# A change to a kernel

A Trainium2 kernel in raw Bass. Each change is traced through the code before it is run; then its result is given, and at the end why.

## The inputs

From the reference program:

~~~python
D_MODEL = 1024
BATCH = 1
SEQ = 256
DEPTH = 1
HEAD_DIM = 64
DSA_HEADS = 16
DSA_KV_DIM = 64
IDX_HEADS = 8
IDX_DIM = 32
DSA_TOPK = 256
NSA_HEADS = 16
NSA_KV_HEADS = 2
NSA_GROUP = NSA_HEADS // NSA_KV_HEADS
CMP_BLOCK = 32
CMP_STRIDE = 16
SEL_BLOCK = 64
SEL_TOPN = 4
WINDOW = 512
SSD_INNER = 2 * D_MODEL
SSD_HEAD_DIM = 64
SSD_HEADS = SSD_INNER // SSD_HEAD_DIM
SSD_GROUPS = 4
SSD_HPG = SSD_HEADS // SSD_GROUPS
SSD_STATE = 128
SSD_CONV_DIM = SSD_INNER + 2 * SSD_GROUPS * SSD_STATE
CONV_WIDTH = 4
SSD_CHUNK = 128
D_FF = 4 * D_MODEL
Q_BLOCK = 128
EPS = 1e-6
NEG = -1e30
IN_SPLITS = (DSA_HEADS * HEAD_DIM, DSA_KV_DIM, DSA_KV_DIM, IDX_HEADS * IDX_DIM, IDX_DIM, IDX_HEADS,
             NSA_HEADS * HEAD_DIM, 6 * NSA_KV_HEADS * HEAD_DIM, 3 * NSA_HEADS,
             SSD_INNER, SSD_CONV_DIM, SSD_HEADS, 3 * D_MODEL)
D_IN = sum(IN_SPLITS)
DEPTH_2 = 2
EPS_RMS = 1e-6
EPS_LN = 1e-5
W_CONV = D_MODEL
CONV_K = 31
W_POOL = D_MODEL
POOL_WINDOWS = (2, 4, 8, 16)
def setup_inputs(seed=0):
    out = dict(first_inputs(seed))
    for name, value in second_inputs(seed + 1).items():
        if name != "x":
            out[name + "_2"] = value
    return out
def setup_inputs(seed=0):
    import zlib
    import numpy as np
    out = dict(_drawn_inputs(seed))
    spreads = {}
    factors = {'dsa_q_norm': 8.0,
     'dsa_k_norm': 8.0,
     'nsa_q_norm': 8.0,
     'nsa_k_norm': 8.0,
     'nsa_cmp_pos': 8.0,
     'ssd_conv_b': 3.809,
     'ssd_d': 6.833,
     'ssd_norm_g': 5.202,
     'norm2_g': 3.207,
     'norm_even_2': 7.798,
     'conv_a_b_2': 61.642,
     'ln_a_g_2': 64.0,
     'ln_a_b_2': 64.0,
     'pool_b_2': 31.372,
     'pool_scale_2': 2.826,
     'norm_odd_2': 39.04,
     'conv_c_b_2': 36.08,
     'b_rg_2': 195.674,
     'b_ig_2': 64.0,
     'final_norm_2': 23.088}
    for name, (base, spread) in spreads.items():
        noise = np.random.default_rng([zlib.crc32(name.encode()), seed]).standard_normal(out[name].shape)
        drawn = base * np.exp(spread * noise) if base else spread * noise
        out[name] = jnp.asarray(drawn.astype(out[name].dtype))
    for name, factor in factors.items():
        out[name] = (out[name] * factor).astype(out[name].dtype)
    return out
~~~

## The kernel

This version passes the check below. Parts that the changes do not touch are left out, as marked.

~~~python
from contextlib import ExitStack
import concourse.bass as bass
from concourse import mybir
F32 = mybir.dt.float32
F32R = mybir.dt.float32r
ALU = mybir.AluOpType
ACT = mybir.ActivationFunctionType
AX = mybir.AxisListType
P = 128
S = 256
NT = S // P
D = 1024
KD = D // P
HD = 64
NEG = -1e30
MARK = -3e38
TOPK = 64
SCALE = HD ** -0.5
N_CMP = 15
SSD_H = 32
FFC = 4 * D // P
LRU_H = 12
CONV_K = 31
WINDOWS = (2, 4, 8, 16)
RING = 5
HIS = 3
AHEAD = 2
TOK = 408
TOK_IW, TOK_NG, TOK_DT, TOK_DV, TOK_VS, TOK_VW = 0, 8, 56, 88, 152, 280
COLUMNS = [("norm1", 8), ("dq_g", 1), ("dk_g", 1), ("nq_g", 1), ("nk_g", 3), ("cmp_pos", 64),
           ("ssd_cw", 96), ("ssd_cb", 24), ("ssd_d", 16), ("ssd_g", 16), ("norm2", 8),
           ("even_g", 8), ("even_cw", 248), ("even_cb", 8), ("ln_g", 8), ("ln_b", 8), ("pool_b", 8),
           ("pool_s", 8), ("odd_g", 8), ("odd_cw", 48), ("odd_cb", 12), ("b_rg", 12), ("b_ig", 12),
           ("lam", 12), ("final_g", 8)]
AT, _n = {}, 0
for _name, _w in COLUMNS:
    AT[_name] = _n
    _n += _w
NCOLS = _n
PHASES = [("iq", 2, 8), ("ik", 1, 8), ("dk", 1, 8), ("kc", 1, 8), ("vc", 1, 8), ("ks", 1, 8), ("kw", 1, 8),
          ("dq", 8, 8), ("nq", 8, 8), ("xbc", 24, 8), ("sz", 16, 8), ("mg", 24, 8),
          ("br_dsa", 8, 8), ("br_nsa", 8, 8), ("br_ssd", 8, 16), ("w_out", 8, 8),
          ("ff1", 32, 8), ("ff2", 8, 32), ("val_glu", 16, 8), ("b_val", 8, 8), ("b_gate", 8, 8),
          ("a_gate", 8, 8), ("pool", 8, 2), ("even_yb", 8, 8), ("even_ya", 8, 8), ("xr", 12, 8), ("gate", 12, 8),
          ("odd_out", 8, 12)]
ON_VECTOR = {"br_dsa", "br_nsa", "br_ssd", "w_out", "ff1", "ff2", "even_yb", "even_ya", "xr", "odd_out"}
TWICE = {"xbc", "sz", "a_gate", "b_gate", "gate", "pool"}
LATE_TAG = {"iq": "h0u", "ik": "h0u", "dk": "h0u", "kc": "h0u", "vc": "h0u", "ks": "h0u", "kw": "h0u", "val_glu": "h2u"}
HEAD = [("job", "iq", 0), ("job", "iq", 1), ("job", "ik", 0), ("job", "dk", 0), ("job", "kc", 0), ("job", "vc", 0),
        ("job", "ks", 0), ("job", "kw", 0)]
LATE = HEAD + [("job", "val_glu", j) for j in range(6)]
GAIN = {"h0u": "norm1", "y": "ssd_g", "h1": "norm2", "h2u": "even_g", "h3u": "odd_g"}
ADDED_BY = {"h1": "w_out", "h2u": "ff2", "h3u": "even_ya", "yb": "pool"}
HF_ROUND = {0: 0, 2: 1, 3: 2, 4: 3}
PLAIN = {"b_val", "pool"}
XT, HH, HL, DQ, NQ, SZ, XB, MGA, MGB, XD = 0, 8, 16, 24, 32, 40, 56, 80, 88, 96
KCP, DK, KC, VC, KS, KW = 40, 44, 45, 46, 47, 48
WTOK, HF0 = 56, 69
WCMP = 80
RL, IDX = 96, 100
IQ, IKZ = 112, 114
XW, HST = 112, 116
HF = 116
FFH, FFL, FFR, FFS = 24, 56, 88, 92
UB, VA, TA, AC, GA, GB, BV, DP, YA, YB, YAL, YBL, SQ = 24, 33, 41, 49, 57, 65, 73, 82, 90, 98, 106, 33, 114
XC, U2, WG, H3L, GG, LA, W1, H3H, LYH, LYL = 24, 36, 48, 84, 60, 72, 96, 108, 36, 72
ARENA = 124
def schedule():
    out = []
    jobs = {name: [("job", name, i) for i in range(n)] for name, n, _ in PHASES}
    def squared(q, projections, tag=None):
        for c, job in enumerate(projections):
            if tag and c >= 1:
                out.append(("lo", tag, c - 1))
            out.extend([job, ("nsq", q, c)])
            if tag:
                out.append(("split", tag, c))
            if c >= 1:
                out.append(("nsum", q, c - 1))
        if tag:
            out.append(("lo", tag, 7))
    out += [("spin", 12), ("fills", 0)]
    for c in range(8):
        if c < 4:
            out += [("nsq", 0, c), ("split", "h0u", c), ("nsum", 0, c), ("lo", "h0u", c)]
        else:
            out += [("split", "h0u", c), ("lo", "h0u", c)]
    out += [("spin", 10)] + [("nsq", 0, c) for c in range(4, 8)]
    for n, job in enumerate(HEAD):
# ... lines 90 to 106 left out
    for n, job in enumerate(jobs["dq"] + jobs["nq"]):
# ... lines 108 to 129 left out
    for i in range(16 + 4):
# ... lines 131 to 134 left out
        if 8 <= i - 4 < 16:
            for c in (2 * (i - 12), 2 * (i - 12) + 1):
                group += [("ysum", c), ("lo", "y", c)]
        if 8 <= i - 3 < 16:
            for c in (2 * (i - 11), 2 * (i - 11) + 1):
# ... lines 140 to 150 left out
    for n, job in enumerate(wide):
# ... lines 152 to 158 left out
        want = (n + 1) * len(filler) // (len(wide) - 2)
        while at < min(want, len(filler)):
            out += filler[at]
            at += 1
# ... lines 163 to 169 left out
    for c in range(8):
        out += [("mgr", c), jobs["br_ssd"][c], ("split", "mix", c)]
    squared(1, jobs["w_out"], "h1")
    for j in range(34):
        if j < 32:
# ... lines 175 to 180 left out
        if j >= 2:
            out.append(("split", "ff", j - 2))
    squared(2, jobs["ff2"], "h2u")
    out.append(("pads",))
# ... lines 185 to 193 left out
    for n, job in enumerate(order):
# ... lines 195 to 227 left out
    for c in range(8):
        out += ([even_yb[4 + c // 2]] if c % 2 == 0 else []) + [("lnout", c)]
        if c >= 3:
            out.append(("split", "ya", c - 3))
    out += [("split", "ya", c) for c in range(5, 8)]
    squared(3, jobs["even_ya"], "h3u")
    for j in range(12):
        out.append(jobs["xr"][j])
# ... lines 236 to 248 left out
    for j in range(12):
# ... lines 250 to 262 left out
        if j >= 3:
            out.append(("split", "ly", j - 3))
    out += [("scanout", 10), ("scanout", 11)] + [("split", "ly", c) for c in range(9, 12)]
    squared(4, jobs["odd_out"])
    out += [("nsum", 4, 7), ("norm", 4)] + [("hf", 4, c) for c in range(8)] + [("store",)]
    at, splits = 0, {}
# ... lines 269 to 280 left out
    assert len(set(out)) == len(out)
    return out
def psum_tenants(steps):
    turns = {"proj": [], "score": [], "turn": [], "pv": [], "mean": []}
    where = {}
    def add(group, key, readers):
        where[key] = (group, len(turns[group]))
        turns[group].append(readers)
    for s in steps:
# ... lines 290 to 317 left out
        elif k == "lnv":
            add("mean", s, "A")
    return where, turns
def program(nc, x_t, w_stream, w_tok, w_cmp, w_rgi, cols, rows, out):
    steps = schedule()
# ... lines 323 to 331 left out
    n_units = at // 8
    assert at % 8 == 0 and w_stream.shape[0] == n_units
    milestone, used, filled_at = 0, {}, {}
    for s in order:
        for b in range(first[s], first[s] + blocks[s]):
            if b % 8 == 7 or b == first[s] + blocks[s] - 1:
                milestone += 1
            if b % 8 == 7:
                used[b // 8] = milestone
        filled_at[s] = milestone
    with ExitStack() as ctx:
        def sb(name, shape):
            return ctx.enter_context(nc.sbuf_tensor(name, shape, F32))
        def psum(name, shape):
            return ctx.enter_context(nc.psum_tensor(name, shape, F32))
        sems = {}
        def sem(name):
            if name not in sems:
                sems[name] = ctx.enter_context(nc.semaphore(name))
            return sems[name]
        def under(name, shape, back):
            return nc.alloc_sbuf_tensor_at(name, shape, F32R, offset=nc.sbuf_base - back)
        arena = sb("arena", [P, ARENA, S])
        arena_r = [under(f"arena_r{c}", [P, 4, S], (ARENA - c) * S * 4) for c in range(0, ARENA, 4)]
        ring = sb("ring", [P, RING, 8, P])
        ring_lo = under("ring_lo", [P, RING, 8, P], RING * 8 * P * 4)
        ring_hi = ctx.enter_context(nc.sbuf_tensor("ring_hi", [P, HIS, 8, P], F32R))
        par = sb("par", [P, NCOLS])
        row = sb("row", [P, 2 * SSD_H])
        tok = sb("tok", [P, NT, TOK])
        sbuf_s = sb("sbuf_s", [P, 4, 512])
        sbuf_t = sb("sbuf_t", [P, 2, 512])
        th = sb("th", [P, 3, S])
        sqb = sb("sqb", [P, 2, S])
        root = sb("root", [P, 2, S])
        rinv = sb("rinv", [P, S])
        kk_d = sb("kk_d", [P, 2, S])
        kk_s = sb("kk_s", [P, 2, 2, S])
        kk_w = sb("kk_w", [P, 2, 2, S])
        kk_c = sb("kk_c", [P, 2, 2, 32])
        kcr = sb("kcr", [P, 2, 2, 32])
        vcl = sb("vcl", [P, 4, P])
        pc = arena[:, RL:RL + 2, :].rearrange("p c s -> p (c s)").rearrange("p (h n) -> p h n", n=32)
        ec = arena[:, RL + 2, :].rearrange("p (h n) -> p h n", n=16)
        rq = sb("rq", [P, 64])
        nrq = sb("nrq", [P, 64])
        pct = arena[:, IQ:IQ + 4, :].rearrange("p (t c) s -> p t (c s)", t=NT)
        bmt = kk_d[:, :, :].rearrange("p a s -> p (a s)").rearrange("p (g n) -> p g n", g=4)
        cbt = kk_s[:, :, :, :].rearrange("p t a s -> p t (a s)")
# ... lines 381 to 394 left out
        ea = sb("ea", [P, 32])
        ac = sb("ac", [P, 96])
        dec = sb("dec", [P, 32])
        half = sb("half", [P, 172])
        m8 = sb("m8", [P, 8])
        srow = sb("srow", [P, 4, 8])
        crow = row[:, 0:48].rearrange("p (r h) -> p r h", r=3)
        wtmp = kk_w[:, :, :, :].rearrange("p a b s -> p a (b s)")[:, :, 0:272]
        bank = {"proj": [psum(f"p_proj{i}", [P, 512]) for i in range(3)],
                "score": [psum(f"p_score{i}", [P, 512]) for i in range(2)],
                "turn": [psum("p_turn", [P, 512])]}
        bank["pv"] = [psum("p_pv", [P, 512])]
        bank["mean"] = [psum("p_mean", [P, 512])]
        xth = bank["mean"][0][:, 0:S]
        rin = bank["mean"][0][:, S:2 * S]
        filled = {g: sem(f"{g}_filled") for g in turns}
        gate_reads = [sum("D" in r for r in turns["proj"][:where[s][1] + 1]) for s in steps
                      if s[0] == "job" and s[1] in ("sz", "a_gate", "b_gate", "gate")]
        read = {(g, e): sem(f"{g}_read_{'act' if e == 'A' else 'dve'}") for g in turns for e in "AD"}
        w_in = [sem(f"w_in{i}") for i in range(RING)]
        def A(c, n=1):
            return arena[:, c, :] if n == 1 else arena[:, c:c + n, :]
        def R(c):
            return arena_r[c // 4][:, c % 4, :]
        def flat(c, n):
            return arena[:, c:c + n, :].rearrange("p c s -> p (c s)")
        wtok = flat(WTOK, 13)[:, 0:8 * TOK].rearrange("p (k n) -> p k n", k=8)
        wcmp = flat(WCMP, 8).rearrange("p (v m e) -> p v m e", v=2, m=16)
        kcp = flat(KCP, 4)[:, 0:2 * 32 * N_CMP].rearrange("p (v m g n) -> p v m g n", v=2, m=16, g=2)
        ikz = arena[:, IKZ:IKZ + 4, :]
        xd = [flat(XD + 8 * t, 8) for t in range(NT)]
        xw, hst = flat(XW, 4), flat(HST, 8)
        ub = flat(UB, 9)[:, 0:8 * (S + 30)].rearrange("p (c s) -> p c s", c=8)
        wrgi = flat(WG, 12).rearrange("p (h m n) -> p h m n", h=12, m=2)
        bv = flat(BV, 9)[:, 0:8 * (S + 16)].rearrange("p (c s) -> p c s", c=8)
        def col(name, i=0):
            return par[:, AT[name] + i:AT[name] + i + 1]
        def gate_of(j):
            if j < 16:
                return A((MGA if j < 8 else MGB) + j % 8)
            return [kk_w[:, 0, 0, :], kk_w[:, 0, 1, :], kk_w[:, 1, 0, :], kk_w[:, 1, 1, :],
                    caus[:, 0, :], caus[:, 1, :], sqb[:, 1, :], root[:, 1, :]][j - 16]
        def ln_gate(c):
            return (bank["score"] + bank["turn"] + bank["pv"])[c % 4][:, 0:S]
        def lru_sum(h):
            at = (bank["turn"] + bank["pv"] + bank["score"])[h // 2 % 4]
            return at[:, S * (h % 2):S * (h % 2) + S]
        def slot(key):
            g, n = where[key]
            return bank[g][n % slots[g]][:, 0:256 if g == "mean" else 512]
        def turn(key):
            return where[key][1]
        def readers_done(eng, key):
            g, n = where[key]
            prev = n - slots[g]
            if prev >= 0:
                for e in turns[g][prev]:
                    eng.wait_ge(read[g, e], sum(e in r for r in turns[g][:prev + 1]))
        def was_read(eng, key, reader="A"):
            g, n = where[key]
            eng.wait_ge(read[g, reader], sum(reader in r for r in turns[g][:n + 1]))
        parts = {"h0u": (lambda c: A(XT + c), lambda c: R(DQ + c), lambda c: R(NQ + c), None, "G"),
                 "y": (lambda c: A(XB + c), lambda c: R(SZ + c), lambda c: R(XB + c), None, "G"),
                 "h1": (lambda c: A(XT + c), lambda c: R(XD + c), lambda c: R(XD + 8 + c), None, "G"),
                 "h2u": (lambda c: A(XT + c), lambda c: R(YA + c), lambda c: R(YAL + c), None, "G"),
                 "h3u": (lambda c: A(XT + c), lambda c: R(HH + c), lambda c: R(HL + c), None, "G"),
                 "h0": (lambda c: A(HF0 + c), lambda c: R(HH + c), lambda c: R(HL + c), "hf_ready", "P"),
                 "h2": (lambda c: A(HF + c), lambda c: R(HH + c), lambda c: R(HL + c), "hf_ready", "P"),
                 "h3": (lambda c: A(HF + c), lambda c: R(H3H + c), lambda c: R(H3L + c), "hf_ready", "P"),
                 "dsa": (lambda c: A(DQ + c), lambda c: R(HH + c), lambda c: R(DQ + c), None, "DP"),
                 "nsa": (lambda c: A(NQ + c), lambda c: R(HL + c), lambda c: R(NQ + c), None, "D"),
                 "mix": (lambda c: A(MGA + c), lambda c: R(HH + c), lambda c: R(HL + c), "mixf_ready", "P"),
                 "ff": (lambda c: A(FFS + c % 4), lambda c: R(FFH + c), lambda c: R(FFL + c), "ffs_ready", "D"),
                 "ya": (lambda c: A(SQ + c), lambda c: R(YA + c), lambda c: R(YAL + c), "yaf_ready", "P"),
                 "yb": (lambda c: A(GB + c), lambda c: R(YB + c), lambda c: R(YBL + c), "ybf_ready", "P"),
                 "ly": (lambda c: A(GG + c), lambda c: R(LYH + c), lambda c: R(LYL + c), "lyf_ready", "P")}
        def source_count(tag, c):
            return c + 1 + (8 * HF_ROUND[int(tag[1])] if tag[0] == "h" else 0)
        split_units = [s[1] for s in steps if s[0] == "wsplit"]
        hi_slot = {u: n % HIS for n, u in enumerate(split_units)}
        hi_before = {u: split_units[n - HIS] if n >= HIS else None for n, u in enumerate(split_units)}
        hi_turn = {u: n + 1 for n, u in enumerate(split_units)}
        unit_of = {}
        for s in order:
            for b in range(first[s], first[s] + blocks[s]):
                unit_of.setdefault(b // 8, s[1])
        def on_gpsimd(u):
            if unit_of[u] in ("br_dsa", "dq", "nq", "val_glu", "b_gate", "a_gate", "even_yb", "xr", "gate"):
                return True
            if unit_of[u] in ("xbc",):
                return hi_turn[u] % 3 > 0
            return hi_turn[u] % 2 == 0
        lo_turn = {}
        for side in (True, False):
            for n, u in enumerate([u for u in split_units if on_gpsimd(u) == side]):
                lo_turn[u] = n + 1
        def remainder(eng, u):
            eng.wait_ge(sem("w_hi_ready"), hi_turn[u])
            return eng.tensor_tensor(ring_lo[:, u % RING, :, :].rearrange("p k n -> p (k n)"),
                                     ring[:, u % RING, :, :].rearrange("p k n -> p (k n)"),
                                     ring_hi[:, hi_slot[u], :, :].rearrange("p k n -> p (k n)").bitcast(F32),
                                     ALU.subtract)
        def part_remainder(eng, tag, c):
            src, hi, lo, _, _ = parts[tag]
            eng.wait_ge(sem(f"hi_{tag}"), c + 1)
            return eng.tensor_tensor(lo(c), src(c), hi(c).bitcast(F32), ALU.subtract)
        qn = [(A(DK), S, 52), (A(KS), S, 54), (A(KW), S, 55),
              (kcr[:, 0, :, :].rearrange("p g n -> p (g n)"), 64, 53)]
        def soft(i):
            if i < 16:
                return i // 8, i % 8, kk_d[:, :, :], DQ, dmask, TOK_DV, None
            u, kind = (i - 16) // 2, (i - 16) % 2
            t, c = u // 8, u % 8
            g = c // 4
            kk = (kk_w if kind else kk_s)[:, g, :, :]
            return t, c, kk, NQ, caus, (TOK_VW if kind else TOK_VS) + 64 * g, kind + 1
        CONSTS, ZEROS, IKZ_ZEROS = 5 + 4 * 16, 21, 17
        SMALL_ZEROS = 14
        block = ctx.enter_context(nc.Block())
        @block.sync
        def _(sp_eng):
            sp_eng.dma_start(par[:, :], cols).then_inc(sem("par_in"), 16)
            for c in range(0, 8, 2):
                sp_eng.dma_start(arena[:, XT + c:XT + c + 2, :], x_t[:, c:c + 2, :]).then_inc(sem(f"x_in{c}"), 16)
            for u in range(n_units):
                if u == RING:
                    sp_eng.dma_start(wtok, w_tok).then_inc(sem("wtok_in"), 16)
                    sp_eng.dma_start(wcmp, w_cmp).then_inc(sem("wcmp_in"), 16)
                if u >= RING:
                    sp_eng.wait_ge(filled["proj"], used[u - RING])
                if u == first["job", "even_ya", 5] // 8:
                    sp_eng.wait_ge(sem("yaf_ready"), 8)
                    sp_eng.dma_start(flat(WG, 12), w_rgi).then_inc(sem("wrgi_in"), 16)
                sp_eng.dma_start(ring[:, u % RING, :, :].rearrange("p k n -> p (k n)"),
                                 w_stream[u]).then_inc(w_in[u % RING], 16)
# ... lines 530 to 534 left out
        def _(pool):
            consts = sem("consts")
            counts, last = {}, []
            def note(semaphore):
                n = str(semaphore.name)
                counts[n] = counts.get(n, 0) + 1
                last[:] = [semaphore, counts[n]]
            def settle():
                if last:
                    pool.wait_ge(*last)
                    last.clear()
            def link(ins):
                ins.then_inc(sem("pool_chain"), 1)
                note(sem("pool_chain"))
                settle()
            n = [0]
            def const(ins):
                ins.then_inc(consts, 1)
                note(consts)
                n[0] += 1
# ... lines 555 to 565 left out
            for g, w in enumerate(WINDOWS):
                for k in range(16):
                    ins = pool.memset(icnt[:, g, k:k + 1], w / min(k + 1, w))
                    const(ins)
            assert n[0] == CONSTS, n[0]
# ... lines 571 to 642 left out
        def _(act):
            act.dma_start(row[:, :], rows).then_inc(sem("row_in"), 16)
            counts, last = {}, []
            def note(semaphore):
                n = str(semaphore.name)
                counts[n] = counts.get(n, 0) + 1
                last[:] = [semaphore, counts[n]]
            def settle():
                if last:
                    act.wait_ge(*last)
                    last.clear()
            def link(ins):
                ins.then_inc(sem("act_chain"), 1)
                note(sem("act_chain"))
                settle()
            def take(key):
                act.wait_ge(filled[where[key][0]], turn(key) + 1)
                return slot(key)
# ... lines 661 to 663 left out
            for s in steps:
# ... lines 665 to 768 left out
                elif k == "uE":
# ... lines 770 to 772 left out
                    l = sbuf_s[:, i % 4, :]
                    act.wait_ge(sem("pv_done"), 48 + max(i - 3, 0))
                    for h in range(4):
                        n = 32 * t + 4 * hq + h
# ... lines 777 to 821 left out
                elif k == "lnout":
# ... lines 823 to 826 left out
                    if c >= 4:
                        act.wait_ge(sem("yaf_ready"), c - 3)
                    act.activation(ln_gate(c), A(AC + c), ACT.Tanh).then_inc(sem("ln_tanh"), 1); note(sem("ln_tanh"))
                elif k == "uroot":
# ... lines 831 to 841 left out
                elif k == "ffsq":
                    j = s[1]
                    was_read(act, ("job", "ff1", j), "D")
                    if j >= 4:
                        act.wait_ge(sem("lo_ff"), j - 3)
                    act.activation(A(FFS + j % 4), A(FFR + j % 4), ACT.Square).then_inc(sem("ffs_ready"), 1); note(sem("ffs_ready"))
                elif k == "rgi":
                    h = s[1]
# ... lines 850 to 911 left out
        def _(dve):
            counts, last = {}, []
            def note(semaphore):
                n = str(semaphore.name)
                counts[n] = counts.get(n, 0) + 1
                last[:] = [semaphore, counts[n]]
            def settle():
                if last:
                    dve.wait_ge(*last)
                    last.clear()
            def link(ins):
                ins.then_inc(sem("dve_chain"), 1)
                note(sem("dve_chain"))
                settle()
            def pair(ins):
                ins.then_inc(sem("dve_chain"), 1)
                note(sem("dve_chain"))
                dve.wait_ge(sem("dve_chain"), counts[str(sem("dve_chain").name)] - 1)
            def take(key):
                dve.wait_ge(filled[where[key][0]], turn(key) + 1)
                return slot(key)
            zeros = [0]
            def fill(ap, value):
                dve.memset(ap, value).then_inc(sem("zeros"), 1)
                note(sem("zeros"))
                zeros[0] += 1
# ... lines 938 to 955 left out
            for s in steps:
# ... lines 957 to 959 left out
                if k == "nsq":
                    _, q, c = s
                    h = HF0 if q == 0 else HF
                    if q == 0 and c % 2 == 0:
                        dve.wait_ge(sem(f"x_in{c}"), 16)
                    dve.tensor_tensor(A(h + c), A(XT + c), A(XT + c), ALU.mult).then_inc(sq, 1); note(sq)
                elif k == "halves":
                    dve.wait_ge(sem("par_in"), 16)
# ... lines 968 to 1005 left out
                elif k == "ffr":
# ... lines 1007 to 1009 left out
                    if j >= 4:
                        dve.wait_ge(sem("ffs_ready"), j - 3)
                    dve.scalar_tensor_tensor(out=A(FFR + j % 4), in0=slot(job)[:, 0:S], scalar=0.0, in1=rinv[:, :],
                                             op0=ALU.max, op1=ALU.mult)\
# ... lines 1014 to 1262 left out
                elif k == "econv":
# ... lines 1264 to 1267 left out
                    if eighth == 0:
                        for cc in (c, c + 1):
                            pair(dve.tensor_scalar(sums[:, S * (cc - c):S * (cc - c) + S], ub[:, cc, 0:S],
                                                   col("even_cw", CONV_K * cc), col("even_cb", cc),
                                                   ALU.mult, ALU.add))
                    for tap in range(4 * eighth + (eighth == 0), min(4 * eighth + 4, CONV_K)):
                        if tap == CONV_K - 1:
                            settle()
# ... lines 1276 to 1289 left out
                elif k == "lsq":
                    c = s[1]
                    dve.tensor_tensor(A(SQ + c), A(AC + c), A(AC + c), ALU.mult).then_inc(sem("lsq_ready"), 1); note(sem("lsq_ready"))
                elif k == "lnv":
                    was_read(dve, s)
# ... lines 1295 to 1297 left out
                elif k == "lnout":
                    c = s[1]
                    dve.wait_ge(sem("ln_tanh"), c + 1)
                    link(dve.scalar_tensor_tensor(out=ln_gate(c), in0=ln_gate(c), scalar=1.0, in1=A(AC + c),
                                                  op0=ALU.add, op1=ALU.mult))
                    dve.scalar_tensor_tensor(out=A(SQ + c), in0=ln_gate(c), scalar=0.5, in1=A(GA + c),
                                             op0=ALU.mult, op1=ALU.mult)\
                        .then_inc(sem("yaf_ready"), 1); note(sem("yaf_ready"))
                elif k == "lw":
                    h = s[1]
                    was_read(dve, ("rgi", h))
                    ig = slot(("rgi", h))[:, S:2 * S]
                    link(dve.scalar_tensor_tensor(out=ig, in0=ig, scalar=1.0, in1=A(XC + h), op0=ALU.add, op1=ALU.mult))
                    dve.scalar_tensor_tensor(out=A(W1 + h), in0=A(LA + h), scalar=1.0, in1=ig,
                                             op0=ALU.add, op1=ALU.mult).then_inc(read["score", "D"], 1); note(read["score", "D"])
                elif k == "scanout":
                    h = s[1]
                    dve.wait_ge(read["proj", "D"], gate_reads[32 + h])
                    dve.scalar_tensor_tensor(out=A(GG + h), in0=lru_sum(h), scalar=0.25, in1=A(GG + h),
                                             op0=ALU.mult, op1=ALU.mult)\
                        .then_inc(sem("lyf_ready"), 1); note(sem("lyf_ready"))
                elif k == "scan":
                    h = s[1]
# ... lines 1321 to 1323 left out
                elif k == "job" and s[1] in ("sz", "a_gate", "b_gate") or k == "gact":
                    if k == "gact":
                        s = s[1]
                    to = {"sz": SZ, "a_gate": GA, "b_gate": GB, "gate": GG}[s[1]] + s[2]
                    b = ths[0]
                    ths[0] += 1
# ... lines 1330 to 1336 left out
                    j = s[2]
                    was_read(dve, s)
                    dve.scalar_tensor_tensor(out=A(GB + j), in0=slot(s)[:, 0:S], scalar=0.5, in1=A(GB + j),
                                             op0=ALU.mult, op1=ALU.mult)\
                        .then_inc(read["proj", "D"], 1); note(read["proj", "D"])
                elif k == "job" and s[1] in ON_VECTOR and s[1] not in ("ff1", "xr"):
                    _, name, j = s
                    dve.wait_ge(filled["proj"], filled_at[s])
                    ps = slot(s)[:, 0:S]
                    done = read["proj", "D"]
                    mine = sum("D" in r for r in turns["proj"][:turn(s) + 1])
                    if name == "br_dsa":
                        dve.wait_ge(sem("mg_ready"), j + 1)
                        dve.tensor_tensor(A(MGA + j), ps, A(MGA + j), ALU.mult).then_inc(done, 1); note(done)
                    elif name in ("br_nsa", "br_ssd"):
                        dve.wait_ge(sem("mg_ready"), (9 if name == "br_nsa" else 17) + j)
                        dve.tensor_tensor(sqb[:, 0, :], ps, gate_of((8 if name == "br_nsa" else 16) + j), ALU.mult).then_inc(done, 1); note(done)
                        dve.wait_ge(done, mine)
                        ins = dve.tensor_tensor(A(MGA + j), A(MGA + j), sqb[:, 0, :], ALU.add)
                        if name == "br_nsa":
                            link(ins)
                        else:
                            ins.then_inc(sem("mixf_ready"), 1); note(sem("mixf_ready"))
                    else:
                        dve.tensor_tensor(A(XT + j), A(XT + j), ps, ALU.add).then_inc(done, 1); note(done)
                        dve.wait_ge(done, mine)
        @block.tensor
        def _(pe):
            pe.wait_ge(sem("zeros"), SMALL_ZEROS)
            seen = set()
            for s in steps:
                k = s[0]
                if k == "spin":
                    for _ in range(s[1]):
                        pe.matmul(bank["pv"][0][:, 0:P], ones[:, :], mean_d[:, :], start=True, stop=True)
                elif k == "nsum":
                    _, q, c = s
                    key = ("norm", q)
                    if c == 0:
                        readers_done(pe, key)
                    pe.wait_ge(sem("sq_ready"), 8 * q + c + 1)
                    mm = pe.matmul(slot(key), mean_d[:, :], A((HF0 if q == 0 else HF) + c),
                                   start=(c == 0), stop=(c == 7), skip_group_check=True)
                    if c == 7:
                        mm.then_inc(filled["mean"], 1)
                elif k == "tok":
                    t = s[1]
                    readers_done(pe, s)
                    if t == 0:
# ... lines 1386 to 1391 left out
                elif k == "acum":
# ... lines 1393 to 1395 left out
                    ps = slot(s)
                    pe.matmul(ps[:, 0:64], upper[:, :], dta[:, :], start=True, stop=True)
                    pe.matmul(ps[:, 64:96], ones[:, :], dta[:, 0:32], start=True, stop=True)\
                        .then_inc(filled["mean"], 1)
                elif k == "cmp_mm":
# ... lines 1401 to 1409 left out
                elif k == "qsq":
# ... lines 1411 to 1413 left out
                    pe.wait_ge(sem("qsq_ready"), i + 1)
                    pe.matmul(slot(s)[:, 0:w], mean_h[:, :], th[:, i % 2, 0:w], start=True, stop=True)\
                        .then_inc(filled["pv"], 1)
                elif k == "idx":
# ... lines 1418 to 1423 left out
                    pe.matmul(ps, A(IQ + m)[:, P * t:P * t + P], ikz[:, 2 * pair:2 * pair + 2, 0:kl],
                              start=True, stop=True).then_inc(filled["score"], 1)
                elif k == "vcmp":
                    readers_done(pe, s)
# ... lines 1428 to 1430 left out
                elif k == "qm":
# ... lines 1432 to 1436 left out
                    for t in range(NT):
                        mm = pe.matmul(slot(key)[:, 32 * t + 2 * n:32 * t + 2 * n + 2],
                                       sqb[:, n % 2, P * t:P * t + P], mean_h[:, 0:P:64], start=True, stop=True)
                    mm.then_inc(sem("qm_done") if n < 15 else filled["mean"], 1)
                elif k == "pA":
# ... lines 1442 to 1444 left out
                    for c in range(8):
                        mm = pe.matmul(slot(s)[:, 64 * c:64 * c + 64], A(NQ + c)[:, P * t:P * t + P],
                                       kk_c[:, c // 4, :, :].rearrange("p h n -> p (h n)"), start=True, stop=True)
                    mm.then_inc(filled["score"], 1)
                elif k == "pT":
# ... lines 1450 to 1456 left out
                elif k == "sA":
# ... lines 1458 to 1465 left out
                    ps = slot(s).rearrange("p (h k) -> p h k", h=2)[:, :, 0:kl]
                    pe.matmul(ps, A(q + c)[:, P * t:P * t + P], kk[:, :, 0:kl], start=True, stop=True)\
                        .then_inc(filled["score"], 1)
                elif k == "sB":
# ... lines 1470 to 1479 left out
                elif k == "sC":
# ... lines 1481 to 1491 left out
                    for h in range(2):
                        for kt in range(t + 1):
                            n = 2 * kt + h
                            mm = pe.matmul(ps[64 * h:64 * h + 64, 0:P], tok[:, kt, v:v + 64],
                                           sbuf_t[:, i % 2, P * n:P * n + P], start=(gate is None and kt == 0),
                                           stop=(kt == t and gate in (None, 2)), skip_group_check=True)
                    mm.then_inc(sem("pv_done"), 1)
                elif k == "xtr":
# ... lines 1500 to 1513 left out
                elif k == "cbt":
                    t = s[1]
                    readers_done(pe, s)
                    for g in range(4):
                        mm = pe.matmul(slot(s)[:, P * g:P * g + P], A(XB + 16 + g)[:, P * t:P * t + P],
                                       A(XB + 20 + g)[:, P * t:P * t + P], start=True, stop=True)
                    mm.then_inc(filled["score"], 1)
                elif k == "st":
# ... lines 1522 to 1524 left out
                    pe.wait_ge(sem("xw_ready"), g + 1)
                    pe.matmul(slot(s)[:, :], bmt[:, g, :], xw[:, 512 * (g % 2):512 * (g % 2) + 512], start=True, stop=True)\
                        .then_inc(filled["score"], 1)
                elif k == "uA":
# ... lines 1529 to 1531 left out
                    for h in range(4):
                        n = 32 * t + 4 * hq + h
                        mm = pe.matmul(slot(s)[:, P * h:P * h + P], dta[:, n:n + 1].to_broadcast([P, P]),
                                       upper[:, :], start=True, stop=True)
                    mm.then_inc(filled["score"], 1)
                elif k == "uB":
# ... lines 1538 to 1544 left out
                    for h in range(4):
                        head = 4 * hq + h
                        o = slot(s)[64 * (h % 2):64 * (h % 2) + 64, P * (h // 2):P * (h // 2) + P]
                        mm = pe.matmul(o, xd[t][:, 64 * head:64 * head + 64], sbuf_s[:, i % 4, P * h:P * h + P],
                                       start=True, stop=(t == 0), skip_group_check=True)
                        if t == 1:
                            mm = pe.matmul(o, hst[:, 64 * head:64 * head + 64], sbuf_t[:, i % 2, P * h:P * h + P],
                                           start=False, stop=True, skip_group_check=True)
                    mm.then_inc(sem("pv_done"), 1)
                elif k == "ysum":
# ... lines 1555 to 1559 left out
                    pe.matmul(slot(key), mean_d[:, :], th[:, c % 3, :], start=(c == 0), stop=(c == 15),
                              skip_group_check=True).then_inc(filled["mean"] if c == 15 else sem("ysum_done"), 1)
                elif k == "lnm":
                    c = s[1]
# ... lines 1564 to 1567 left out
                    mm = pe.matmul(slot(key), mean_d[:, :], A(AC + c), start=(c == 0), stop=(c == 7),
                                   skip_group_check=True)
                    if c == 7:
                        mm.then_inc(filled["mean"], 1)
                elif k == "lnv":
                    readers_done(pe, s)
                    for c in range(8):
                        pe.wait_ge(sem("lsq_ready"), c + 1)
                        mm = pe.matmul(slot(s), mean_d[:, :], A(SQ + c), start=(c == 0), stop=(c == 7))
                    mm.then_inc(filled["mean"], 1)
                elif k == "rgi":
# ... lines 1579 to 1582 left out
                    for m in range(2):
                        mm = pe.matmul(slot(s)[:, S * m:S * m + S], wrgi[:, h, m, :], A(XC + h), start=True, stop=True)
                    mm.then_inc(filled["score"], 1)
                elif k == "job":
                    _, name, j = s
                    n, b0 = blocks[s], first[s]
                    readers_done(pe, s)
                    tag = {"br_dsa": "dsa", "br_nsa": "nsa", "br_ssd": "y", "w_out": "mix", "ff1": "h1", "ff2": "ff", "val_glu": "h2", "b_val": "h2",
                           "b_gate": "h2", "a_gate": "h2", "even_yb": "yb", "even_ya": "ya", "xr": "h3u", "gate": "h3",
                           "odd_out": "ly"}.get(name, "h0")
                    if s in LATE:
                        tag = LATE_TAG[name]
# ... lines 1595 to 1598 left out
                        pe.wait_ge(sem("hf_ready"), 8 * HF_ROUND[2] + 8)
                        rhs = [A(HF + c) for c in range(8)]
                    elif name == "pool":
                        pe.wait_ge(sem("dp_ready"), 2 * (j // 2) + 2)
                        rhs = [A(DP + 2 * (j // 2)), A(DP + 2 * (j // 2) + 1)]
                    else:
                        rhs = [(parts[tag][1](c), parts[tag][2](c)) for c in range(n)]
                    for c in range(n):
                        b = b0 + c
                        u = b // 8
                        if name in PLAIN:
                            if b % 8 == 0:
                                pe.wait_ge(w_in[u % RING], 16 * (u // RING + 1))
                            mm = pe.matmul(slot(s)[:, 0:S], ring[:, u % RING, b % 8, :], rhs[c],
                                           start=(c == 0), stop=(c == n - 1))
                        else:
                            if fresh and tag == "dsa":
                                pe.wait_ge(sem("lo_dsa_pool" if c % 2 else "lo_dsa"), c // 2 + 1)
                            elif fresh:
                                pe.wait_ge(sem(f"lo_{tag}"), c + 1)
                            if b % 8 == 0:
                                pe.wait_ge(sem("w_lo_pool" if on_gpsimd(u) else "w_lo_dve"), lo_turn[u])
                            w_hi, w_lo = ring_hi[:, hi_slot[u], b % 8, :], ring_lo[:, u % RING, b % 8, :]
                            hi, lo = rhs[c]
                            pe.matmul(slot(s)[:, 0:S], w_hi, hi, start=(c == 0), stop=False)
                            pe.matmul(slot(s)[:, 0:S], w_hi, lo, start=False, stop=False)
                            mm = pe.matmul(slot(s)[:, 0:S], w_lo, hi, start=False, stop=(c == n - 1))
                        if b % 8 == 7 or c == n - 1:
                            mm.then_inc(filled["proj"], 1)
def kernel(**inputs):
    import numpy as np
    import concourse.bacc as bacc
    from concourse.bass_utils import run_bass_kernel_spmd
    a = {k: np.asarray(v) for k, v in inputs.items()}
    w = a["w_in"][0]
    cuts = np.cumsum([0, 1024, 64, 64, 256, 32, 8, 1024, 768, 48, 2048, 3072, 32, 3072])
    (dq, dk, dv, iq, ik, iw, nq, nkv, ng, sz, xbc, dt, mg) = [w[:, cuts[i]:cuts[i + 1]] for i in range(13)]
    kc, vc, ks, vs, kw, vw = [nkv[:, 128 * i:128 * i + 128] for i in range(6)]
    def tiles(m):
        K, N = m.shape
        return m.reshape(K // 128, 128, N // 128, 128).transpose(2, 0, 1, 3)
    even = a["w_in_even_2"][0]
    val, glu, a_gate, b_val, b_gate = [even[:, 1024 * i:1024 * i + 1024] for i in range(5)]
    odd = a["w_in_odd_2"][0]
    weights = {
        "iq": tiles(iq), "ik": tiles(np.concatenate([ik] * 4, axis=1)), "dk": tiles(np.concatenate([dk, dk], axis=1)),
        "kc": tiles(kc), "vc": tiles(vc), "ks": tiles(ks), "kw": tiles(kw), "dq": tiles(dq), "nq": tiles(nq),
        "xbc": tiles(xbc), "sz": tiles(sz), "mg": tiles(mg),
        "br_dsa": tiles(a["w_br_dsa"][0]), "br_nsa": tiles(a["w_br_nsa"][0]), "br_ssd": tiles(a["w_br_ssd"][0]),
        "w_out": tiles(a["w_out"][0]), "ff1": tiles(a["w_ff1"][0]), "ff2": tiles(a["w_ff2"][0]),
        "val_glu": np.stack([tiles(val), tiles(glu)], axis=1).reshape(16, 8, 128, 128),
        "b_val": tiles(b_val), "b_gate": tiles(b_gate), "a_gate": tiles(a_gate),
        "pool": a["pool_w_2"][0].reshape(4, 2, 128, 2, 128).transpose(0, 3, 1, 2, 4).reshape(8, 2, 128, 128),
        "even_ya": tiles(a["w_out_even_2"][0][:D]), "even_yb": tiles(a["w_out_even_2"][0][D:]), "xr": tiles(odd[:, :1536]), "gate": tiles(odd[:, 1536:]),
        "odd_out": tiles(a["w_out_odd_2"][0]),
    }
    parts = []
# ... lines 1656 to 1663 left out
    def chunks(v):
        return v.reshape(-1, 128).T
    def twice(v):
        return np.concatenate([v, v]).reshape(128, 1)
    pos = a["nsa_cmp_pos"][0].reshape(64, 64).T
    columns = {
# ... lines 1670 to 1687 left out
    arrays = {k: np.ascontiguousarray(v) for k, v in arrays.items()}
    nc = bacc.Bacc("TRN2", target_bir_lowering=False, num_devices=1)
    aps = [nc.dram_tensor(k, v.shape, mybir.dt.from_np(v.dtype), kind="ExternalInput").ap() for k, v in arrays.items()]
    out = nc.dram_tensor("out_t", (128, 8, 256), F32, kind="ExternalOutput").ap()
    program(nc, *aps, out)
    r = run_bass_kernel_spmd(nc, [arrays], core_ids=[0])
    got = r.results[0]["out_t"]
    return np.ascontiguousarray(got.transpose(1, 0, 2).reshape(1024, 256).T)[None]
~~~

## The check

Each version is built for the chip and then run in the instruction-level simulator with its race detector on. The run must end, and the outputs must be finite and agree with the reference within bounds. A version can fail by a data race, a semaphore race, a deadlock, NaN or inf, wrong values, a read of memory that it has not written, or a refusal by the build. The simulator fills memory that was never written with NaN and refuses most reads of bytes that still belong to an earlier tile. The race detector takes semaphore waits and drains, with what follows from them, as order. Queue order serves between TensorE's matmuls and transposes, except in the row-tile case below; on another engine it does not order a compute instruction's write after an earlier compute instruction's read, whatever the distance. It also counts as data races, when nothing orders them, two engines on one PSUM bank and 32-partition quadrant, reads included; two matmuls from different row tiles of one tiling mode into one bank and quadrant; and two Pool instructions in which different Q7 cores both read or both write the same 16 partitions, the cores being counted from each operand's start partition. A wait on an engine's compute instruction covers its earlier compute instructions. Most reads of SBUF or PSUM bytes last written under another tensor's name are refused, padding included.

## Change 1, to the kernel above

~~~diff
--- before.py
+++ after.py
@@ -53,6 +53,7 @@
 ADDED_BY = {"h1": "w_out", "h2u": "ff2", "h3u": "even_ya", "yb": "pool"}
 HF_ROUND = {0: 0, 2: 1, 3: 2, 4: 3}
 PLAIN = {"b_val", "pool"}
+SIDE_BY_SIDE = [("job", name, j) for name in ("w_out", "ff2", "even_ya", "odd_out") for j in range(7)]
 XT, HH, HL, DQ, NQ, SZ, XB, MGA, MGB, XD = 0, 8, 16, 24, 32, 40, 56, 80, 88, 96
 KCP, DK, KC, VC, KS, KW = 40, 44, 45, 46, 47, 48
 WTOK, HF0 = 56, 69
@@ -416,6 +417,8 @@
             return arena[:, c, :] if n == 1 else arena[:, c:c + n, :]
         def R(c):
             return arena_r[c // 4][:, c % 4, :]
+        def both(c):
+            return arena_r[c // 4][:, c % 4:c % 4 + 2, :]
         def flat(c, n):
             return arena[:, c:c + n, :].rearrange("p c s -> p (c s)")
         wtok = flat(WTOK, 13)[:, 0:8 * TOK].rearrange("p (k n) -> p k n", k=8)
@@ -453,6 +456,14 @@
         def was_read(eng, key, reader="A"):
             g, n = where[key]
             eng.wait_ge(read[g, reader], sum(reader in r for r in turns[g][:n + 1]))
+        def pair_at(tag, c):
+            if tag == "mix":
+                return HH + 2 * c
+            if tag == "ff":
+                return FFH + 2 * c
+            if tag == "ya":
+                return (YA if c < 4 else YAL - 8) + 2 * c
+            return (XC if c < 6 else WG - 12) + 2 * c
         parts = {"h0u": (lambda c: A(XT + c), lambda c: R(DQ + c), lambda c: R(NQ + c), None, "G"),
                  "y": (lambda c: A(XB + c), lambda c: R(SZ + c), lambda c: R(XB + c), None, "G"),
                  "h1": (lambda c: A(XT + c), lambda c: R(XD + c), lambda c: R(XD + 8 + c), None, "G"),
@@ -463,11 +474,15 @@
                  "h3": (lambda c: A(HF + c), lambda c: R(H3H + c), lambda c: R(H3L + c), "hf_ready", "P"),
                  "dsa": (lambda c: A(DQ + c), lambda c: R(HH + c), lambda c: R(DQ + c), None, "DP"),
                  "nsa": (lambda c: A(NQ + c), lambda c: R(HL + c), lambda c: R(NQ + c), None, "D"),
-                 "mix": (lambda c: A(MGA + c), lambda c: R(HH + c), lambda c: R(HL + c), "mixf_ready", "P"),
-                 "ff": (lambda c: A(FFS + c % 4), lambda c: R(FFH + c), lambda c: R(FFL + c), "ffs_ready", "D"),
-                 "ya": (lambda c: A(SQ + c), lambda c: R(YA + c), lambda c: R(YAL + c), "yaf_ready", "P"),
+                 "mix": (lambda c: A(MGA + c), lambda c: R(pair_at("mix", c)), lambda c: R(pair_at("mix", c) + 1),
+                        "mixf_ready", "P"),
+                 "ff": (lambda c: A(FFS + c % 4), lambda c: R(pair_at("ff", c)), lambda c: R(pair_at("ff", c) + 1),
+                        "ffs_ready", "D"),
+                 "ya": (lambda c: A(SQ + c), lambda c: R(pair_at("ya", c)), lambda c: R(pair_at("ya", c) + 1),
+                        "yaf_ready", "P"),
                  "yb": (lambda c: A(GB + c), lambda c: R(YB + c), lambda c: R(YBL + c), "ybf_ready", "P"),
-                 "ly": (lambda c: A(GG + c), lambda c: R(LYH + c), lambda c: R(LYL + c), "lyf_ready", "P")}
+                 "ly": (lambda c: A(GG + c), lambda c: R(pair_at("ly", c)), lambda c: R(pair_at("ly", c) + 1),
+                        "lyf_ready", "P")}
         def source_count(tag, c):
             return c + 1 + (8 * HF_ROUND[int(tag[1])] if tag[0] == "h" else 0)
         split_units = [s[1] for s in steps if s[0] == "wsplit"]
@@ -1358,6 +1373,8 @@
                         else:
                             ins.then_inc(sem("mixf_ready"), 1); note(sem("mixf_ready"))
                     else:
+                        if s in SIDE_BY_SIDE:
+                            link(dve.tensor_tensor(A(XT + j), A(XT + j), slot(s)[:, S:2 * S], ALU.add))
                         dve.tensor_tensor(A(XT + j), A(XT + j), ps, ALU.add).then_inc(done, 1); note(done)
                         dve.wait_ge(done, mine)
         @block.tensor
@@ -1620,9 +1637,14 @@
                                 pe.wait_ge(sem("w_lo_pool" if on_gpsimd(u) else "w_lo_dve"), lo_turn[u])
                             w_hi, w_lo = ring_hi[:, hi_slot[u], b % 8, :], ring_lo[:, u % RING, b % 8, :]
                             hi, lo = rhs[c]
-                            pe.matmul(slot(s)[:, 0:S], w_hi, hi, start=(c == 0), stop=False)
-                            pe.matmul(slot(s)[:, 0:S], w_hi, lo, start=False, stop=False)
-                            mm = pe.matmul(slot(s)[:, 0:S], w_lo, hi, start=False, stop=(c == n - 1))
+                            if s in SIDE_BY_SIDE:
+                                pe.matmul(slot(s).rearrange("p (h s) -> p h s", h=2), w_hi, both(pair_at(tag, c)),
+                                          start=(c == 0), stop=False, skip_group_check=True)
+                            else:
+                                pe.matmul(slot(s)[:, 0:S], w_hi, hi, start=(c == 0), stop=False)
+                                pe.matmul(slot(s)[:, 0:S], w_hi, lo, start=False, stop=False)
+                            mm = pe.matmul(slot(s)[:, 0:S], w_lo, hi, start=False, stop=(c == n - 1),
+                                           skip_group_check=s in SIDE_BY_SIDE)
                         if b % 8 == 7 or c == n - 1:
                             mm.then_inc(filled["proj"], 1)
 def kernel(**inputs):
~~~

### Trace

1. The hunks, in order.
- `SIDE_BY_SIDE`: jobs j = 0..6 of `w_out`, `ff2`, `even_ya`, `odd_out`; job 7 of each keeps the old form.
- `both(c)`: a two-chunk float32r view inside `arena_r[c // 4]`.
- `pair_at(tag, c)`: the arena chunk of the hi part of chunk c; lo sits one chunk above.
- `parts`: hi and lo of `mix`, `ff`, `ya`, `ly` move to these chunks; sources and semaphores stay.
- VectorE: one added `link(tensor_tensor)` adds PSUM columns `S:2 * S` of the proj slot into `A(XT + j)`.
- TensorE: one matmul of `w_hi` against `both(...)` over the whole 512-column proj slot replaces two; the `w_lo` matmul still targets `0:S`.

2. Does `both` stay inside one `arena_r` tensor? It needs `c % 4` to be at most 2. The bases are HH = 8, FFH = 24, YA = 90, YAL - 8 = 98, XC = 24, WG - 12 = 36. All are even, so `c % 4` is 0 or 2. For `ya` c = 0, chunk 90 gives `arena_r88[:, 2:4]`; for c = 7, 112 gives `arena_r112[:, 0:2]`. Both chunks are written through `R`, the same tensor name that `both` reads.

3. The matmul and its accumulation. The output is [128, 2, 256] fp32, 2 KiB, one bank; the moving operand has 512 elements. At c = 0, `start=True` clears the bank's written-bits and writes all 512 columns, hi product left and lo product right. The `w_lo` matmul with `start=False` adds onto `0:S`, whose bits are set. At c = 1 and later the wide matmul adds onto both halves. The Trainium skill, "PSUM — Partial Sum Buffer", states that a matmul without the first flag adds where the bit is set, so left plus right equals the three old products. `mm` is still the last matmul and carries `filled["proj"]`. The wide matmul has `stop=False` on every trip; `skip_group_check=True` is passed on both instructions of the group.

4. The added VectorE add. It follows `dve.wait_ge(filled["proj"], filled_at[s])`, and has one PSUM input. `link` waits for it before the second add reads `A(XT + j)`. The second add increments `done`, which covers the earlier read of the right half, so `readers_done` on TensorE still guards the slot. The count of `read["proj", "D"]` is unchanged. `even_yb` reaches the same branch but is not in the list. `dve_chain` grows by 28 and its waits come from `counts`.

5. `mix` and `ff` addresses. `mix` covered hi 8..15 and lo 16..23; it now covers 8/9, 10/11, ..., 22/23, the same sixteen chunks. The earlier tenants are hi of `dsa` (8..15) and hi of `nsa` (16..23), read by `br_dsa` and `br_nsa` jobs. The schedule has `("mgr", c), jobs["br_ssd"][c], ("split", "mix", c)`, and the split follows `mixf_ready`, raised after VectorE waited on `filled["proj"]` for `br_ssd` c. Matmuls finish in order, so earlier jobs are covered; the position of the `br_nsa` jobs is left out. `ff` covered 24..55 and 56..87; it now covers 24..87 interleaved, ending at 86/87, below FFR = 88. The `ff1` jobs read `h1` at 96..111, outside that range.

6. `ya` addresses. Old: hi 90..97, lo 106..113. New: c = 0..3 give 90/91 to 96/97, and c = 4..7 give 106/107 to 112/113. YB at 98..105 is skipped, which matters because `even_yb` jobs 4..7 run inside the `lnout` loop. The source `A(SQ + c)` starts at 114. The last earlier tenant of both ranges is `h2u`, read on TensorE only by the late `val_glu` jobs 0..5. Chunk 91 is now written at c = 0 by the remainder engine, after `hi_ya`, which follows `yaf_ready`. By then VectorE has passed `was_read(dve, ("lnv",))`, downstream of TensorE work issued after those jobs. That orders the writes.

7. `ly` addresses. Old: hi 36..47, lo 72..83. New: c = 0..5 give 24/25, 26/27, 28/29, 30/31, 32/33, 34/35; c = 6..11 give 48/49 up to 58/59. Chunks 24..35 are XC and 48..59 are `wrgi`. Neither range was written by this split before. XC chunk h is read by the `rgi` matmul (`A(XC + h)`) and by `lw` (`in1=A(XC + h)`). Split c overwrites XC chunks 2c and 2c + 1, so it runs through XC at twice the loop's pace.

8. Are those reads over when the split writes? The second loop issues `("split", "ly", j - 3)` at trip j: c = 0 at j = 3 takes XC 0 and 1, c = 3 at j = 6 takes XC 6 and 7, c = 5 at j = 8 takes XC 10 and 11. If `rgi` and `lw` for heads 10 and 11 came at trips 10 and 11 of that loop, they would read overwritten chunks. The bodies of both loops are left out. The printed lines constrain the answer. `lru_sum(h)` uses turn, pv and both score banks, with h = 4..7 on the score banks, which `rgi` also fills and `lw` rewrites. Sharing them works most simply when `rgi` and `lw` finish before the scans. H3H = 108 and H3L = 84 are placed clear of XC, WG, LA and W1 for the `gate` jobs. Old lo at LA + c and old hi at U2 + c show that those arrays were still live per head. The new layout leaves both alone.

9. Ordering on semaphores for `ly`. The hi write waits on `lyf_ready` c + 1, raised by `scanout` c on VectorE, which covers every earlier VectorE instruction, `lw` included when it precedes in `steps`. Each `lw` begins with `was_read(dve, ("rgi", h))`, which follows ScalarE's read of the `rgi` result and so the matmul that read `A(XC + h)` and `wrgi`. Thus split c is safe when `lw` for heads up to 2c + 1 precedes `scanout` c. The tail prints `("scanout", 10), ("scanout", 11)`, so `scanout` lags two trips: `scanout` 5 stands at j = 7. For c = 6..11 the `rgi` of heads 2c - 12 and 2c - 11 must be done; `scanout` 6 stands at j = 8. With `lw` in the first loop this closes; the printed lines do not fix its place.

10. Name checks. After the split, chunks 24..35 and 48..59 are read only through `R` and `both` by `odd_out`, after `lo_ly` c + 1. The final `nsq` and `hf` use XT and HF = 116. No `A` read of those chunks is printed after the split.

11. Weighing. The matmul, the PSUM bits, the added VectorE add and the `mix`, `ff`, `ya` layouts close on printed lines. No printed line shows a fault. The riskiest access is the hi and lo write of `ly` into XC 10/11 and `wrgi`, closed by `scanout`'s `.then_inc(sem("lyf_ready"), 1)` behind `lw`, provided the last `lw` precedes `scanout` 5. Should it not, a data race or a refused read would be met there. The forecast is a pass.

Verdict before the run: it passes the check (chance of passing: 62 in 100).

### Result

The version passed the check. It also gave the right result on a Trainium2 chip.

## Why change 1 passed

A near version read memory that it had not written, or went out of bounds:

~~~text
RuntimeError: Attempt to read data for sbuf tensor arena_all_80 (id: 38) accessed memory that's potentially conflicting with
  - arena_r8_51 (line 354, 
~~~

From that version to this one:

~~~diff
--- before.py
+++ after.py
@@ -355,5 +355,4 @@
         arena = sb("arena", [P, ARENA, S])
         arena_r = [under(f"arena_r{c}", [P, 4, S], (ARENA - c) * S * 4) for c in range(0, ARENA, 4)]
-        arena_all = under("arena_all", [P, ARENA, S], ARENA * S * 4)
         ring = sb("ring", [P, RING, 8, P])
         ring_lo = under("ring_lo", [P, RING, 8, P], RING * 8 * P * 4)
@@ -419,6 +418,6 @@
         def R(c):
             return arena_r[c // 4][:, c % 4, :]
-        def both(h, l):
-            return arena_all[:, min(h, l):max(h, l) + 1:abs(h - l), :]
+        def both(c):
+            return arena_r[c // 4][:, c % 4:c % 4 + 2, :]
         def flat(c, n):
             return arena[:, c:c + n, :].rearrange("p c s -> p (c s)")
@@ -458,4 +457,12 @@
             g, n = where[key]
             eng.wait_ge(read[g, reader], sum(reader in r for r in turns[g][:n + 1]))
+        def pair_at(tag, c):
+            if tag == "mix":
+                return HH + 2 * c
+            if tag == "ff":
+                return FFH + 2 * c
+            if tag == "ya":
+                return (YA if c < 4 else YAL - 8) + 2 * c
+            return (XC if c < 6 else WG - 12) + 2 * c
         parts = {"h0u": (lambda c: A(XT + c), lambda c: R(DQ + c), lambda c: R(NQ + c), None, "G"),
                  "y": (lambda c: A(XB + c), lambda c: R(SZ + c), lambda c: R(XB + c), None, "G"),
@@ -468,11 +475,13 @@
                  "dsa": (lambda c: A(DQ + c), lambda c: R(HH + c), lambda c: R(DQ + c), None, "DP"),
                  "nsa": (lambda c: A(NQ + c), lambda c: R(HL + c), lambda c: R(NQ + c), None, "D"),
-                 "mix": (lambda c: A(MGA + c), lambda c: R(HH + c), lambda c: R(HL + c), "mixf_ready", "P"),
-                 "ff": (lambda c: A(FFS + c % 4), lambda c: R(FFH + c), lambda c: R(FFL + c), "ffs_ready", "D"),
-                 "ya": (lambda c: A(SQ + c), lambda c: R(YA + c), lambda c: R(YAL + c), "yaf_ready", "P"),
+                 "mix": (lambda c: A(MGA + c), lambda c: R(pair_at("mix", c)), lambda c: R(pair_at("mix", c) + 1),
+                        "mixf_ready", "P"),
+                 "ff": (lambda c: A(FFS + c % 4), lambda c: R(pair_at("ff", c)), lambda c: R(pair_at("ff", c) + 1),
+                        "ffs_ready", "D"),
+                 "ya": (lambda c: A(SQ + c), lambda c: R(pair_at("ya", c)), lambda c: R(pair_at("ya", c) + 1),
+                        "yaf_ready", "P"),
                  "yb": (lambda c: A(GB + c), lambda c: R(YB + c), lambda c: R(YBL + c), "ybf_ready", "P"),
-                 "ly": (lambda c: A(GG + c), lambda c: R(LYH + c), lambda c: R(LYL + c), "lyf_ready", "P")}
-        wide_parts = {"mix": lambda c: both(HH + c, HL + c), "ff": lambda c: both(FFH + c, FFL + c),
-                      "ya": lambda c: both(YA + c, YAL + c), "ly": lambda c: both(LYH + c, LYL + c)}
+                 "ly": (lambda c: A(GG + c), lambda c: R(pair_at("ly", c)), lambda c: R(pair_at("ly", c) + 1),
+                        "lyf_ready", "P")}
         def source_count(tag, c):
             return c + 1 + (8 * HF_ROUND[int(tag[1])] if tag[0] == "h" else 0)
@@ -1630,5 +1639,5 @@
                             hi, lo = rhs[c]
                             if s in SIDE_BY_SIDE:
-                                pe.matmul(slot(s).rearrange("p (h s) -> p h s", h=2), w_hi, wide_parts[tag](c),
+                                pe.matmul(slot(s).rearrange("p (h s) -> p h s", h=2), w_hi, both(pair_at(tag, c)),
                                           start=(c == 0), stop=False, skip_group_check=True)
                             else:
~~~

The weak point was the new moving operand of the wide matmul, which reads the hi and lo parts of one chunk in a single access. The deciding rule comes from the check, and the message shows it at work: most reads of bytes last written under another tensor's name are refused.

The near version kept the old addresses and read through a new alias, `arena_all[:, min(h, l):max(h, l) + 1:abs(h - l), :]`. The split had written those bytes through `R(c)`, under the `arena_r` names. The message names `arena_all_80` against `arena_r8_51`. `arena_r8` holds chunks 8..11, so the access is likely `w_out` job 0 at c = 0, reading `both(HH + c, HL + c)`, chunks 8 and 16.

This version drops the alias. `pair_at` makes hi and lo neighbours, and `both(c)` returns `arena_r[c // 4][:, c % 4:c % 4 + 2, :]`, the tensor that `R` writes. Every base (8, 24, 90, 98, 24, 36) is even, so `c % 4` is 0 or 2 and a pair never leaves its four-chunk tensor.

The passing kernel read its split parts under the `arena_r` name that `R` had written and so never met the refusal. The near version was not run on a chip; its bytes were likely written and ordered by `lo_{tag}`, so the refusal likely concerns names only.

The trace in hindsight. Step 2 decided it: even bases keep `both` inside the tensor that `R` writes. Step 5 names only the last tenants, hi of `dsa` (8..15) and hi of `nsa` (16..23); by `parts`, `h0` had its hi and lo at HH 8..15 and HL 16..23 as well, an older tenant that the step does not list. Steps 5, 6, 8 and 9 rested on left-out lines: the positions of `br_nsa`, `val_glu`, `rgi` and `lw`. The pass with the race detector on, and right values on the chip, settle the doubt of steps 8, 9 and 11: the `ly` writes into chunks 24..35 and 48..59 are ordered after the reads of XC and `wrgi`. It also settles step 3: the simulator accepts the wide matmul with `stop=False` throughout.

To carry over. When a change merges two reads of aliased SBUF into one wider operand, check that the wide view uses the tensor name under which those bytes were last written and stays inside that tensor. When the data is moved to make that so, list the earlier tenants of each new address and the wait that ends their reads.
